# A change to a kernel

A Trainium2 kernel in Tile. Each change is traced through the code before it is run; then its result is given, and at the end why.

## The inputs

From the reference program:

~~~python
D_MODEL = 1024
BATCH = 1
SEQ = 256
DEPTH = 1
HG_HEADS = 4
HG_HEAD_K = 128
HG_HEAD_V = 128
HG_KEY = HG_HEADS * HG_HEAD_K
HG_VAL = HG_HEADS * HG_HEAD_V
GLA_HEADS = 4
GLA_HEAD_K = 64
GLA_HEAD_V = 128
GLA_KEY = GLA_HEADS * GLA_HEAD_K
GLA_VAL = GLA_HEADS * GLA_HEAD_V
GLA_GATE_RANK = 16
GLA_GATE_NORMALIZER = 16.0
MIX_WIDTH = HG_VAL + GLA_VAL
IN_SPLITS = (HG_KEY, HG_KEY, HG_VAL, HG_VAL, GLA_KEY, GLA_KEY, GLA_VAL, GLA_GATE_RANK, GLA_VAL)
IN_WIDTH = sum(IN_SPLITS)
CHUNK = 64
PEER_HEADS = 8
PEER_N_KEYS = 128
PEER_N_EXPERTS = PEER_N_KEYS * PEER_N_KEYS
PEER_QUERY_DIM = 256
PEER_HALF = PEER_QUERY_DIM // 2
PEER_TOPK = 16
PEER_BLOCK = 128
EPS = 1e-6
N_BRANCH = 4
BRANCH_W = D_MODEL // 2
DN_HEADS = 4
DN_DK = BRANCH_W // DN_HEADS
DN_DV = BRANCH_W // DN_HEADS
DN_CHUNK = 64
CONV_W = 4
GM_GROUPS = 4
GM_CH = BRANCH_W // GM_GROUPS
GM_CHUNK = 128
SW_HEADS = 8
SW_KV_HEADS = 2
SW_HD = BRANCH_W // SW_HEADS
SW_WINDOW = 128
SW_BLOCK = 128
MEM_LEN = 256
def setup_inputs(seed=0):
    out = dict(first_inputs(seed))
    for name, value in second_inputs(seed + 1).items():
        if name != "x":
            out[name + "_2"] = value
    return out
def setup_inputs(seed=0):
    import zlib
    import numpy as np
    out = dict(_drawn_inputs(seed))
    spreads = {}
    factors = {'hg_lower_logits': 4.292,
     'hg_norm_g': 3.03,
     'gla_norm_g': 2.877,
     'norm_mem_2': 6.334,
     'sinks_2': 120.897,
     'dn_norm_2': 4.532,
     'gm_norm_2': 8.0,
     'spatial_b_2': 5.462,
     'norm2_g': 2.878}
    for name, (base, spread) in spreads.items():
        noise = np.random.default_rng([zlib.crc32(name.encode()), seed]).standard_normal(out[name].shape)
        drawn = base * np.exp(spread * noise) if base else spread * noise
        out[name] = __import__('jax').numpy.asarray(drawn.astype(out[name].dtype))
    for name, factor in factors.items():
        out[name] = (out[name] * factor).astype(out[name].dtype)
    return out
~~~

## The kernel

This version passes the check below. Parts that the changes do not touch are left out, as marked.

~~~python
from contextlib import ExitStack
import numpy as np
import concourse.bass as bass
import concourse.tile as tile
from concourse import mybir
from concourse._compat import with_exitstack
F32 = mybir.dt.float32
F32R = mybir.dt.float32r
BF = mybir.dt.bfloat16
I32 = mybir.dt.int32
U32 = mybir.dt.uint32
AF = mybir.ActivationFunctionType
OP = mybir.AluOpType
AX = mybir.AxisListType
PSUM = bass.MemoryType.PSUM
P = 128
T = 256
NB = T // P
D = 1024
# ... lines 20 to 28 stand in the diff
LEVELS = (1, 2, 4, 8, 16, 32, 64)
C_N1, C_NP, C_NM, C_BG, C_HG, C_CW, C_SB = 0, 8, 16, 24, 26, 34, 82
C_END = 86
R_HN, R_GN, R_DN, R_AL, R_DT, R_SK = 0, 128, 256, 384, 388, 392
R_END = R_GM = 400
M_ID, M_TRI, M_LOW, M_UP = 0, 1, 2, 3
(G_IN, G_V, G_G, G_OUT, G_Q, G_V2, G_MEM, G_QKV, G_SWQ, G_XMQ, Z_GU, Z_GV, G_AGAIN, Z_GZ, Z_SW, Z_XM, Z_DN, G_GATE,
 G_O2, G_END) = (0, 3, 5, 7, 9, 10, 15, 17, 20, 21, 22, 23, 24, 29, 30, 31, 32, 33, 45, 47)
AGAIN = G_AGAIN - G_QKV
STREAM = (*range(10), 3, 4, *range(10, 22), *range(15, 20), *range(22, 40))
SPLIT = ((G_IN, G_Q), (Z_GU, G_AGAIN), (Z_GZ, G_END))
UP_B, UP_C, UP_M, UP_A = 0, 1, 2, 3
def run(*gens):
    live = list(gens)
    while live:
        for g in list(live):
            try:
                next(g)
            except StopIteration:
                live.remove(g)
def weave(main, fill, rate):
    due, more, i = 0.0, True, 0
    for waits in main:
        if waits is True:
            next(fill)
            yield
            continue
        due += rate(i) if callable(rate) else rate
        i += 1
        while more and due >= 1.0:
            due -= 1.0
            try:
                next(fill)
            except StopIteration:
                more = False
        yield
    yield from fill
def pace(main, step, fills, gap):
# ... lines 67 to 73 left out
    for waits in main:
        if waits is not True:
# ... lines 76 to 83 left out
def until(d, *keys):
    for _ in range(10000):
        if all(k in d for k in keys):
            return
        yield True
    raise KeyError(keys)
def chain(*gens):
    for g in gens:
        yield from g
@with_exitstack
def kernel_body(ctx, tc, I, out, dbg=None):
    nc = tc.nc
    dbg = dbg or {}
# ... lines 97 to 114 stand in the diff
        return t.rearrange("p (c n) -> p c n", c=2)
    def load_to(n, queue=nc.sync):
        while state["next"] < min(n, 4 * G_END):
            i = state["next"]
            raw[i] = slot(f"w{i}")
            queue.dma_start(out=raw[i], in_=I["wts"][4 * STREAM[i // 4] + i % 4])
            state["next"] += 1
    def cut(x, hi, lo, eng=None):
        S.copy(hi, x)
        (eng or V).tensor_tensor(out=lo, in0=x, in1=hi.bitcast(F32), op=OP.subtract)
# ... lines 125 to 131 stand in the diff
    def wt(g, c):
        i = 4 * g + c // 2
        load_to(i + 1 + state["depth"])
        cut_to(i + 1 + state["ahead"])
        return chunks(raw[i])[:, c % 2]
    def wt2(g, c):
        wt(g, c)
        return [p[:, c % 2] for p in parts[4 * g + c // 2]]
    xv = I["x"].rearrange("o (b p) d -> p (o b) d", p=P)
    xr = [slot(f"x{b}") for b in range(NB)]
    mats = cpool.tile([P, 4, P], F32, name="mats")
    ident, tri, low, up = [mats[:, i] for i in range(4)]
# ... lines 144 to 170 left out
    G.iota(iota16, pattern=[[1, 16]], base=0, channel_multiplier=0, allow_small_or_imprecise_dtypes=True)
    def bank(name, tag="pj"):
        return psum.tile([P, 512], F32, tag=tag, name=name)
    def bank4(name, tag="ps"):
        return bank(name, tag).rearrange("p (a b) -> p a b", b=P)
    def small(name, *shape, dt=F32, bufs=2):
        return work.tile([P, *shape], dt, tag=name, name=name, bufs=bufs)
    def rstd(ss, n, scale, name, eps=EPS):
        t = small(f"rsa{n}", n)
        V.tensor_scalar(t, ss, scale, eps, op0=OP.mult, op1=OP.add)
        r = small(f"rsb{n}", n)
        if state["pool"]:
            G.tensor_tensor(out=r, in0=t, in1=mhalf.to_broadcast([P, n]), op=OP.pow)
            return r
        ri, u = r.bitcast(I32), small(f"rsc{n}", n)
        V.tensor_single_scalar(ri, t.bitcast(I32), 1, op=OP.logical_shift_right)
        V.tensor_scalar(ri, ri, -1.0, float(0x5F3759DF), op0=OP.mult, op1=OP.add)
        for _ in range(3):
            V.scalar_tensor_tensor(u, r, -0.5, r, op0=OP.mult, op1=OP.mult)
# ... lines 190 to 196 stand in the diff
        S.activation(j[:, :width], x, AF.Square, accum_out=ss)
        return rstd(ss, 1, 1.0 / width, name)
    def rstd2(ss):
        t = small("rst2", 2)
        V.tensor_scalar(t[:, 0:1], ss[:, 0:1], ss[:, 1:2], EPS, op0=OP.add, op1=OP.add)
        G.tensor_tensor(out=t[:, 1:2], in0=t[:, 0:1], in1=mhalf, op=OP.pow)
        return t[:, 1:2]
    def halves_rstd(x, junk, adds, meanwhile=lambda: None):
        ss = small("ssh", 2)
        for nh in range(2):
            s = slice(nh * 512, (nh + 1) * 512)
            adds[nh](s)
            S.activation(junk[:, s], x[:, s], AF.Square, scale=D ** -0.5, accum_out=ss[:, nh:nh + 1])
# ... lines 210 to 212 left out
    def transposed(x, put, n=KC, scale=None):
        for h in range(n // 4):
            pt = bank4("pt")
            for c in range(4):
                cc = 4 * h + c
                if scale is None:
# ... lines 219 to 224 stand in the diff
    def put_into(dst):
        def put(h, pt):
            o = dst[:, 4 * h:4 * h + 4]
            if h % 2:
                V.tensor_copy(o, pt)
            else:
                S.copy(o, pt)
        return put
    def gained(o, pt, gain, h):
        V.tensor_tensor(out=o, in0=pt, in1=gain[:, 4 * h:4 * h + 4, None].to_broadcast([P, 4, P]), op=OP.mult)
    def mm3(ps, first, second, start, stop):
        (fh, fl), (sh, sl) = first, second
        TE.matmul(ps, fh, sh, start=start, stop=False)
        TE.matmul(ps, fh, sl, start=False, stop=False)
        TE.matmul(ps, fl, sh, start=False, stop=stop)
    def proj_tok(g, xT, name, n=KC, c0=0, w0=0):
        ps = bank(name)
        for c in range(n):
            x = xT(c0 + c)
            if isinstance(x, tuple):
# ... lines 245 to 250 stand in the diff
    def proj_chan(ps, g, cb, xT):
        s = slice(cb * P, (cb + 1) * P)
        for c in range(KC):
            x = xT(c)
            if isinstance(x, tuple):
# ... lines 256 to 269 stand in the diff
            t = xT[b][:, 4 * h:4 * h + 4]
            if b == 0:
                gained(t, pt, chan[:, C_N1:C_N1 + 8], h)
            else:
                for c in range(4):
                    S.activation(t[:, c], pt[:, c], AF.Copy, scale=chan[:, C_N1 + 4 * h + c:C_N1 + 4 * h + c + 1])
            cut(t, xh[h][:, :, tb], xl[h][:, :, tb])
        xs = scaled(xr[b], f"n1{b}")
        yield
        yield from transposed(xs, put)
    def xT_all(c):
        return xh[c // 4][:, c % 4], xl[c // 4][:, c % 4]
    def xT_of(b):
        def f(c):
            return tuple(t[c // 4][:, c % 4, b * P:(b + 1) * P] for t in (xh, xl))
        return f
# ... lines 286 to 288 left out
    gls_ = slot3("gls", 2 * KC, 16, F32R)
    gls = gls_[:, :KC], gls_[:, KC:]
    def bounds():
        V.tensor_tensor(out=lb[:, 0], in0=l0, in1=l1, op=OP.max)
        V.tensor_tensor(out=lb[:, 1], in0=l0, in1=lb[:, 0], op=OP.subtract)
        V.tensor_tensor(out=lb[:, 2], in0=l1, in1=lb[:, 0], op=OP.subtract)
        S.activation(lb[:, 1:3], lb[:, 1:3], AF.Exp)
        V.tensor_tensor(out=lb[:, 3], in0=lb[:, 1], in1=lb[:, 2], op=OP.add)
        V.reciprocal(lb[:, 4], lb[:, 3])
        V.tensor_tensor(out=fb, in0=lb[:, 2], in1=lb[:, 4], op=OP.mult)
        V.tensor_scalar(fb, fb, 0.5, None, op0=OP.mult)
        V.tensor_tensor(out=fa, in0=lb[:, 1], in1=lb[:, 4], op=OP.mult)
# ... lines 301 to 309 stand in the diff
        ps = bank(name)
        for j in range(2):
            proj_chan(ps[:, j * T:(j + 1) * T], g, 2 * hh + j, xT_all)
        return ps
    def by_block(ap, b):
        return ap.rearrange("p (j b t) -> p j b t", j=2, b=NB)[:, :, b]
    def front_chan():
        two = psum.tile([P, 2, 512], F32, tag="acc", bufs=1, name="hf")
        pss = [bank("hf"), bank("hf"), two[:, 0], two[:, 1]]
        for c in range(KC):
            for cb in range(4):
                mm3(pss[cb][:, :T], [w[:, cb * P:(cb + 1) * P] for w in wt2(G_IN, c)], xT_all(c), c == 0, c == KC - 1)
        for h in range(4):
            th = small("th", 512)[:, :T]
            S.activation(th, pss[h][:, :T], AF.Tanh, scale=0.5)
            for b in range(NB):
                t = th[:, b * P:(b + 1) * P]
# ... lines 327 to 333 stand in the diff
        glow = slot("glow")[:16, :T]
        V.tensor_copy(glow, ps[:16, :T])
        for hh in range(2):
            ps = chan_pair(G_IN + 1, hh, "hq")
            th = small("th", 512)
            S.activation(th, ps, AF.Tanh, scale=0.5)
            ph = slot("ph")[:, :512]
            S.activation(ph, ps, AF.Copy, scale=0.5)
            for b in range(NB):
                V.scalar_tensor_tensor(q1[b][:, 2 * hh:2 * hh + 2], by_block(th, b), 1.0, by_block(ph, b),
                                       op0=OP.add, op1=OP.mult)
# ... lines 345 to 360 left out
        ps = chan_pair(G_IN + 2, 0, "gq")
        for b in range(NB):
            S.activation(q1[b][:, 4:6], by_block(ps, b), AF.Copy, scale=64.0 ** -0.5)
        yield
        ps = chan_pair(G_IN + 2, 1, "gk")
        for b in range(NB):
            S.copy(k1[b][:, 4:6], by_block(ps, b))
        yield
    def gate_tok(dst, ps, gain):
        th = small("th", 512)
        S.activation(th, ps, AF.Tanh, scale=0.5)
        V.scalar_tensor_tensor(th, th, 1.0, ps, op0=OP.add, op1=OP.mult)
        V.tensor_tensor(out=dst, in0=th.rearrange("p (h d) -> p h d", h=4),
                        in1=gain[:, None, :].to_broadcast([P, 4, P]), op=OP.mult)
    def front_v(b):
        for half in range(2):
            if b == 0:
                ps = yield from proj_tok(G_V + half, xT_of(b), "v")
            else:
                ps = yield from proj_tok(G_V2 + half, lambda c: xT[b][:, c], "v")
            S.copy(v1[b][:, 4 * half:4 * half + 4], ps.rearrange("p (h d) -> p h d", h=4))
            yield
    def front_gate(b):
        for half in range(2):
            ps = yield from proj_tok(G_G + half, (lambda c: xT[b][:, c]) if b else xT_of(b), "g")
            gate_tok(og[b][:, 4 * half:4 * half + 4], ps, rows[:, (R_HN, R_GN)[half]:(R_HN, R_GN)[half] + P])
            yield
    s1 = slot3("s1", 8)
    G.memset(s1[:, 4:8], 0.0)
# ... lines 390 to 393 left out
        return v[:, :, :, 0], v[:, :, :, 1]
# ... lines 395 to 403 stand in the diff
        fill.memset(kl, 0.0)
        todo = []
        def scores(level, kt, qt):
            m = LEVELS[level - 1] if level else 0
            for i0, hs in ((0, (0, 1, 2, 3)), (4, (4, 6)), (6, (5, 7))):
                ps = bank4("lv")
                n = len(hs)
                ps, o = ps[:, :n], sc[:, i0:i0 + n]
# ... lines 412 to 417 left out
                for j, h in enumerate(hs):
                    t, p0, p1 = head_rows(h)
# ... lines 420 to 425 stand in the diff
                    V.copy_predicated(o, m.bitcast(I32), ps)
                else:
                    V.tensor_tensor(out=o, in0=ps, in1=m, op=OP.mult)
            todo.clear()
        scores(0, k, q)
        yield
        for m in LEVELS:
            sh = [P, 6, P // (2 * m), m]
            (p0, p1), (s0, _) = halves(pfx, m), halves(sfx, m)
            V.tensor_tensor(out=halves(ql, m)[1], in0=halves(q, m)[1], in1=p1, op=OP.mult)
# ... lines 436 to 440 left out
            for _ in range(lag):
                yield
            scores(1 + LEVELS.index(m), kl if m > 1 else k, ql)
# ... lines 444 to 447 left out
        if b + 1 < NB:
            V.tensor_tensor(out=kl, in0=k, in1=sfx, op=OP.mult)
        if b:
            V.tensor_tensor(out=ql, in0=q, in1=pfx, op=OP.mult)
        mx[b] = sc, ql, kl
        yield
    def mixer_state(b):
        _, ql, kl = mx[b]
        for g0, g1 in ((0, 4), (4, 6)):
            pt = bank4("kst_p")
            for t in range(g0, g1):
                TE.transpose(pt[:, t - g0], kl[:, t], ident)
            S.copy(ql[:, g0:g1], pt[:, :g1 - g0])
        yield
        for g in range(2):
            pt = bank4("st_p")
            for hh in range(4):
                t, p0, p1 = head_rows(4 * g + hh)
                TE.matmul(pt[p0:p1, hh], ql[:, t, p0:p1], v1[b][:, 4 * g + hh], start=True, stop=True)
# ... lines 467 to 471 left out
                    S.copy(s1[p0:p0 + 64, 4 + hh], pt[p0:p0 + 64, hh])
        yield
    def mixer_out(b):
        sc, ql, _ = mx[b]
        mix = slot("mix")
        ss = small("ss8", 8)
        pos = []
        for g in range(2):
            po = bank4("o1")
            pos.append(po)
            for hh in range(4):
                h = 4 * g + hh
# ... lines 484 to 489 stand in the diff
        for g, po in enumerate(pos):
            sq = small("th", 512).rearrange("p (a b) -> p a b", a=4)
            S.activation(sq, po, AF.Square)
            V.tensor_reduce(out=ss[:, 4 * g:4 * g + 4], in_=sq, axis=AX.X, op=OP.add)
            if b == 0:
                rs.append(rstd(ss[:, 4 * g:4 * g + 4], 4, 1.0 / P, "on"))
# ... lines 496 to 500 left out
        for g, (m, r) in enumerate(zip(mixes, rs)):
            if b or g:
                V.tensor_tensor(out=m, in0=pos[g], in1=og[b][:, 4 * g:4 * g + 4], op=OP.mult)
            V.tensor_tensor(out=m, in0=m, in1=r[:, :, None].to_broadcast([P, 4, P]), op=OP.mult)
        yield
        mixT = slot3("mixT", 8) if b else (slot3("mixh", 8, P, F32R), slot3("mixl", 8, P, F32R))
        yield
        def put(h, pt):
            cut(pt, *[t[:, 4 * h:4 * h + 4] for t in mixT])
        yield from transposed(mix, put_into(mixT) if b else put)
        for nh in range(2):
            ps = yield from proj_tok(G_OUT + nh, lambda c: mixT[:, c] if b else tuple(t[:, c] for t in mixT), "wo")
            o = xr[b][:, nh * 512:(nh + 1) * 512]
            V.tensor_tensor(out=o, in0=ps, in1=o, op=OP.add)
            if b == 0:
                if nh == 0:
                    hn[b], score["ss"] = slot("hn0"), small("ssh", 2)
                S.activation(hn[b][:, nh * 512:(nh + 1) * 512], o, AF.Square, scale=D ** -0.5,
                             accum_out=score["ss"][:, nh:nh + 1])
                load_to(4 * G_Q + 6 + 6 * nh)
            yield
        dump("h1", xr[b], lambda d: d[b * P:(b + 1) * P])
    idx = [cpool.tile([P, 8, 16], I32, name=f"idx{b}") for b in range(NB)]
    gw = [cpool.tile([P, 8, 16], F32, name=f"gw{b}") for b in range(NB)]
    act = cpool.tile([P, 8, 16], F32, name="act")
    hn, hnT, rowt, score = {}, {}, {}, {}
    def load_keys():
        rowt["n2"] = row(0, "row_n2")
        sk = [slot3(f"skT{i}", 8) for i in range(2)]
        for i in range(2):
            S.dma_start(out=sk[i], in_=I["skT"][:, i * 1024:(i + 1) * 1024].rearrange("p (h n) -> p h n", h=8))
        rowt["sk"] = sk
    def peer_norm(b):
# ... lines 534 to 541 left out
        hnT[b] = slot3(f"hnT{b}", 8)
        yield
        yield from transposed(hn[b], put_into(hnT[b]))
    def top8(src, vals, idxs, i):
        o = slice(8 * i, 8 * i + 8)
        if i:
            V.match_replace(out=src, in_to_replace=vals[:, 0:8], in_values=src, imm_value=-3.0e38)
        V.max(out=vals[:, o], in_=src)
        V.max_index(idxs[:, o], vals[:, o], src)
    def peer_scores(b, h):
        if b and (b, h // 4) not in score:
            score[b, h // 4] = slot3(f"score{h // 4}", 8)
        pq = bank("pq")
        for j in range(2):
            g, cb = divmod(2 * h + j, 4)
            proj_chan(pq[:, j * P:(j + 1) * P], G_Q + g + 2 * (g > 0), cb, lambda c: hnT[b][:, c])
            yield
        qT = small("qT", 2, P)
        S.copy(qT, pq[:, :2 * P].rearrange("p (j t) -> p j t", j=2))
        yield
# ... lines 562 to 565 left out
        s = score[b, h // 4][:, 2 * (h % 4):2 * (h % 4) + 2] if b else small("sc2", 2, P)
        S.copy(s, psc[:, :2])
        score[b, "of", h] = s[:, 0], s[:, 1]
        yield
    def first_scores():
        ps = [bank("pq"), bank("pq")]
# ... lines 572 to 579 left out
    routed = {}
    def peer_select(b, h):
# ... lines 582 to 590 left out
        V.tensor_tensor(out=cand, in0=tv[:, 0, :, None].to_broadcast([P, 16, 16]),
                        in1=tv[:, 1, None, :].to_broadcast([P, 16, 16]), op=OP.add)
# ... lines 593 to 610 left out
        first = (b, h) == (0, 0)
        if first:
# ... lines 613 to 615 left out
        nm, es, ex = small("nm", 1), small("es", 1), small("ex", 16)
        S.activation(nm, best[:, 0:1], AF.Copy, scale=-1.0)
        S.activation(ex, best, AF.Exp, bias=nm, accum_out=es)
        places(8 if first else 0, 16)
        routed[b, h] = True
        yield
        V.reciprocal(es, es)
# ... lines 623 to 683 stand in the diff
            V.tensor_tensor(out=x[:, s], in0=x[:, s], in1=a.rearrange("p a n -> p (a n)")[:, s], op=OP.add)
        def scale(s):
            V.scalar_tensor_tensor(x[:, s], x[:, s], r, nf[:, s], op0=OP.mult, op1=OP.mult)
        r = halves_rstd(x, junk, (add, add))
        cut_to(4 * Z_GV + 1, G)
# ... lines 689 to 696 stand in the diff
        hh2[b] = slot3(f"hh{b}", 8, P, F32R), slot3(f"hl{b}", 8, P, F32R)
        def put(h, pt):
# ... lines 699 to 705 stand in the diff
        yield
        V.scalar_tensor_tensor(xr[b], xr[b], r, rowt["nf"], op0=OP.mult, op1=OP.mult)
        dump("x2", xr[b], lambda d: d[b * P:(b + 1) * P])
        yield
    mk, mv = {}, {}
    def memory():
        memT = []
        for b in range(NB):
            t = slot(f"mem{b}")
            S.dma_start(out=t, in_=I["mem"].rearrange("o (b p) d -> p (o b) d", p=P)[:, b])
            memT.append(slot3(f"memT{b}", 8))
            def put(h, pt):
                gained(memT[b][:, 4 * h:4 * h + 4], pt, chan[:, C_NM:C_NM + 8], h)
# ... lines 719 to 735 left out
    def pre2(b):
        hT[b] = slot3(f"hT{b}", 8)
        def put(h, pt):
            s = slice(4 * h, 4 * h + 4)
            gained(hT[b][:, s], pt, chan[:, C_NP:C_NP + 8], h)
# ... lines 741 to 785 left out
        ps = bank("swk")
# ... lines 787 to 800 left out
        ps = bank(name)
# ... lines 802 to 826 left out
        V.tensor_tensor(out=z, in0=ba[:, 4:8], in1=rows[:, R_DT:R_DT + 4], op=OP.add)
        V.scalar_tensor_tensor(g, z, -1.0, z, op0=OP.mult, op1=OP.min)
        S.activation(g, g, AF.Exp)
        S.activation(g, g, AF.Ln, bias=one)
# ... lines 831 to 834 left out
        V.scalar_tensor_tensor(g, z, 0.0, g, op0=OP.max, op1=OP.add)
        V.scalar_tensor_tensor(g, g, -1.0, nea, op0=OP.mult, op1=OP.mult)
        V.tensor_scalar(beta, beta, 0.5, 0.5, op0=OP.mult, op1=OP.add)
        yield
        ps = bank4("gc")
# ... lines 840 to 846 left out
        V.tensor_tensor(out=ekd, in0=ps[:, 0, 4:8], in1=gc, op=OP.subtract)
        S.activation(egc, gc, AF.Exp)
        S.activation(ekd, ekd, AF.Exp)
        V.tensor_scalar(hb, beta, 0.5, None, op0=OP.mult)
# ... lines 851 to 856 left out
        S.activation(dL, dL, AF.Exp, scale=-1.0)
        yield
        V.scalar_tensor_tensor(nbe, beta, -1.0, egc, op0=OP.mult, op1=OP.mult)
        V.tensor_tensor(out=dT, in0=dT, in1=tri[:, None, :].to_broadcast([P, 4, P]), op=OP.mult)
        V.tensor_tensor(out=dL, in0=dL, in1=low[:, None, :].to_broadcast([P, 4, P]), op=OP.mult)
        return beta, egc, ekd, nbe, hb, dT, dL
    st = {}
    def deltanet(b):
# ... lines 865 to 867 left out
        X = slot3("X", 8)
# ... lines 869 to 871 left out
        ps = bank4("l2p")
# ... lines 873 to 897 left out
        pq = bank4("kq")
# ... lines 899 to 901 left out
        V.tensor_tensor(out=dT, in0=pq, in1=dT, op=OP.mult)
# ... lines 903 to 912 left out
        V.tensor_tensor(out=X[:, 4:8], in0=idb, in1=Lm, op=OP.subtract)
# ... lines 914 to 922 left out
        for i in range(2, 8):
# ... lines 924 to 934 left out
            lo, hi = [h_[:, 0:4] for h_ in halves(X, LEVELS[i - 1])][0], [h_[:, 4:8] for h_ in halves(X, LEVELS[i - 1])][1]
# ... lines 936 to 982 left out
        V.tensor_reduce(out=ss, in_=o[:, 4:8], axis=AX.X, op=OP.add)
# ... lines 984 to 1006 left out
    def branch_T(n, b, z=None):
# ... lines 1008 to 1010 left out
            V.tensor_tensor(out=y, in0=y, in1=B2[z, "of", b], op=OP.mult)
# ... lines 1012 to 1015 left out
        def put(h, pt):
            cut(pt, *parts_)
        yield from transposed(y, put, n=4)
# ... lines 1019 to 1035 left out
        ps = bank4("sp")
# ... lines 1037 to 1045 left out
    def sliding(b):
        yield from until(B2, ("swq", b))
        q = B2["swq", b]
        sc = slot3("sws", 8)
# ... lines 1050 to 1066 left out
        V.tensor_reduce(out=m, in_=sc, axis=AX.X, op=OP.max)
        V.scalar_tensor_tensor(m, m, sc_, sk, op0=OP.mult, op1=OP.max)
        V.tensor_scalar(nm, m, -1.0, None, op0=OP.mult)
        V.tensor_tensor(out=es, in0=sk, in1=m, op=OP.subtract)
# ... lines 1071 to 1076 left out
        V.tensor_tensor(out=su, in0=su, in1=es, op=OP.add)
# ... lines 1078 to 1102 left out
        V.tensor_tensor(out=y.rearrange("p (h d) -> p h d", h=8), in0=po.rearrange("p (h d) -> p h d", h=8),
                        in1=su[:, :, None].to_broadcast([P, 8, 64]), op=OP.mult)
# ... lines 1105 to 1141 left out
        V.tensor_tensor(out=y.rearrange("p (h d) -> p h d", h=4), in0=po,
                        in1=su[:, :, None].to_broadcast([P, 4, P]), op=OP.mult)
# ... lines 1144 to 1149 left out
        for nh in range(2):
# ... lines 1151 to 1158 left out
        for nh, b in order:
# ... lines 1160 to 1172 left out
    def finish_T(b):
        fin[b] = slot3(f"mh{b}", 8, P, F32R), slot3(f"ml{b}", 8, P, F32R)
        def put(h, pt):
            hi, lo = [t[:, 4 * h:4 * h + 4] for t in fin[b]]
            S.activation(hi, pt, AF.Copy, scale=0.5)
            V.scalar_tensor_tensor(lo, pt, 0.5, hi.bitcast(F32), op0=OP.mult, op1=OP.subtract)
# ... lines 1179 to 1183 left out
        for nh in range(2):
# ... lines 1185 to 1189 left out
            V.tensor_tensor(out=o[:, s], in0=ps, in1=rowt["np"][:, s], op=OP.mult)
            yield
        for nh in range(2):
# ... lines 1193 to 1196 left out
    def both(f, *a, **k):
        for b in range(NB):
            yield from f(*a, b, **k)
    n0, n1 = norm1(0), norm1(1)
    for g, n in ((n0, 0), (n1, 0), (n0, 0), (n1, 1), (n0, 1), (n1, 2), (n0, 3), (n1, 4)):
        next(g, None)
        cut_to(n)
    run(n0, n1)
    bounds()
    state.update(ahead=3, share=3)
    run(front_chan())
    half_gains = rows[:, :R_AL].rearrange("p (a b) -> p a b", b=P)
    V.tensor_scalar(half_gains, half_gains, 0.5, None, op0=OP.mult)
    state.update(depth=7, ahead=3)
    run(weave(chain(front_v(0), front_gate(0)), mixer_levels(0, 2), 1.0))
    state["depth"] = 0
    load_to(4 * G_Q + 2)
    load_keys()
    def front_rest():
        yield from front_gate(1)
        yield from front_v(1)
    rest = front_rest()
    def after(g, n, k):
        for h, m in ((g, n), (rest, k)):
            for _ in range(m):
                next(h, None)
    mo, pn = mixer_out(0), peer_norm(0)
    after(mo, 2, 2)
    run(mo)
    load_to(53)
    after(pn, 1, 2)
    run(pn)
# ... lines 1229 to 1235 stand in the diff
    def block2_consts():
        rowt["nf"] = row(1, "row_nf")
        wsm = [slot3(f"wsm{i}", 3, 264) for i in range(3)]
        for c in range(KC):
            S.dma_start(out=wsm[c // 3][:, c % 3], in_=I["w_small"][:, c * 264:(c + 1) * 264])
# ... lines 1241 to 1245 left out
        S.dma_start(out=swT, in_=I["swT"].rearrange("p (g t) -> p g t", g=4))
        V.tensor_tensor(out=swT, in0=swT, in1=tri[:, None, :].to_broadcast([P, 4, P]), op=OP.mult)
        B2["swT"] = swT
    def routes():
        for h in range(1, 8):
            if h == 4:
                state["scored"] = True
            yield from peer_scores(0, h)
            yield from peer_select(0, h)
        for h in range(8):
            yield from peer_select(1, h)
    def shadow():
        yield from rest
        yield from mixer_levels(1, 1)
        yield from mixer_out(1)
        yield from peer_norm(1)
        for h in range(8):
            yield from until(score, (0, "of", h))
            yield from peer_scores(1, h)
        yield from step(block2_consts)
        state["depth"] = 4
        yield from memory()
        yield from until(routed, ("out", 0))
        yield from pre2(0)
        yield from small_proj(0)
        yield from qkv(0)
        yield from q_proj(G_SWQ, "swq", 0)
        yield from q_proj(G_XMQ, "xmq", 0)
        state["depth"] = 0
        yield from deltanet(0)
# ... lines 1276 to 1291 stand in the diff
    state["ahead"] = -1
    lo, sp = last_out(1), chain(spatial_u(Z_GU, "gmu", [0]), spatial_u(Z_GV, "gmv", [0]))
    next(lo)
    for _ in range(4):
        next(sp)
    next(lo)
    for _ in range(2):
        next(sp)
    run(lo, sp)
    state.update(depth=4, ahead=3)
    run(spatial_u(Z_GU, "gmu", [1]))
    run(spatial_u(Z_GV, "gmv", [1]))
    def tail_main():
# ... lines 1305 to 1317 left out
        for waits in merge(3):
            yield waits
            i += waits is not True
# ... lines 1321 to 1325 left out
        yield from both(branch_T, UP_C, z="zsw")
        yield from memory_attn(1)
        yield from both(branch_T, UP_M, z="zxm")
# ... lines 1329 to 1333 left out
        yield from both(branch_T, UP_A, z="zdn")
# ... lines 1335 to 1339 left out
def pack(inputs):
    a = {k: np.asarray(v) for k, v in inputs.items()}
    f = np.float32
    def tiles(w):
# ... lines 1344 to 1349 left out
    hq, hf, hi, hg, gq, gk, gv, gl, gg = [w[:, o[i]:o[i + 1]] for i in range(9)]
    o = np.concatenate([[0], np.cumsum([1536, 512, 4, 4, 1024, 512, 512, 128, 128, 512, 512, 512, 4096])])
    dq, dz, db, da, guv, gz, sq, sk, sv, sz, xq, xz, gt = [w2[:, o[i]:o[i + 1]] for i in range(13)]
    main = np.concatenate([hf, hq, gq, gk, hi, gv, hg, gg], 1)
# ... lines 1354 to 1373 left out
    gains = np.stack([a["norm2_g"][0], a["norm_f_g"], a["norm_post_2"][0]])
    i = np.arange(P)
    eye = np.eye(P, dtype=f)
    tri = (i[:, None] <= i[None, :]).astype(f)
    low = (i[:, None] > i[None, :]).astype(f)
    mats = np.stack([eye, tri, low, low.T], 1)
    x = i[:, None] ^ i[None, :]
    lv = [(x >= m) & (x < 2 * m) & (i[:, None] < i[None, :]) for m in LEVELS]
    lvl = np.stack(lv, 1).astype(f)
    skT = a["peer_sub_keys"][0].reshape(16, P, P).transpose(2, 0, 1).reshape(P, 16 * P)
    swT = a["spatial_w_2"][0].transpose(2, 0, 1).reshape(P, 4 * P)
# ... lines 1385 to 1398 stand in the diff
        aps[name] = nc.dram_tensor(f"in_{name}_dram", v.shape, mybir.dt.from_np(v.dtype),
                                   kind="ExternalInput").ap()
    out = nc.dram_tensor("out_0_dram", (1, T, D), F32, kind="ExternalOutput").ap()
# ... lines 1402 to 1405 left out
~~~

## The check

Each version is built for the chip and then run in the instruction-level simulator with its race detector on. The run must end, and the outputs must be finite and agree with the reference within bounds. A version can fail by a data race, a semaphore race, a deadlock, NaN or inf, wrong values, a read of memory that it has not written, or a refusal by the build. The simulator fills memory that was never written with NaN and refuses most reads of bytes that still belong to an earlier tile. Tile gives a tile its slot at its first write; tiles of one tag take their slots in the order in which the code first writes them, while other ready work may be reordered; a deadlock over slots is found when the kernel is built.

## Change 1, to the kernel above

~~~diff
--- before.py
+++ after.py
@@ -20,9 +20,10 @@
 KC = D // P
 EPS = 1e-6
 NEG = -1.0e30
-AHEAD = 5
-LAG = 12
-N_SLOT = 45
+AHEAD, LAG = (3, 4), (2, 3)
+N_SLOT, N_PAIR = 28, 6
+N_EARLY, N_LATE = 8, 4
+SLOT_US = 2.7
 ZW = 7.0
 SHARE, AH, LAST = 2, 2, 4
 SC_OF = (0, 1, 2, 3, 4, 6, 5, 7)
@@ -97,18 +98,33 @@
     V, S, G, TE = nc.vector, nc.scalar, nc.gpsimd, nc.tensor
     cpool = ctx.enter_context(tc.tile_pool(name="consts", bufs=1))
     big = ctx.enter_context(tc.tile_pool(name="big", bufs=N_SLOT))
+    pairs = ctx.enter_context(tc.tile_pool(name="pairs", bufs=N_PAIR))
     work = ctx.enter_context(tc.tile_pool(name="work", bufs=2))
     psum = ctx.enter_context(tc.tile_pool(name="psum", bufs=3, space=PSUM))
+    first, late = ctx.enter_context(ExitStack()), {}
+    early = first.enter_context(tc.tile_pool(name="early", bufs=N_EARLY))
     ctx.enter_context(tc.manual_schedule())
     def slot(name, dt=F32):
         return big.tile([P, 1024], dt, tag="slot", name=name)
     def slot3(name, n, w=P, dt=F32):
         return slot(name, dt)[:, :n * w].rearrange("p (a b) -> p a b", b=w)
+    def early3(name, n, w=P, dt=F32):
+        t = early.tile([P, 1024], dt, tag="early", name=name)
+        return t[:, :n * w].rearrange("p (a b) -> p a b", b=w)
+    turn = {"at": 0, "ring": N_PAIR}
+    def pair(name, dt=F32):
+        k = turn["at"] % turn["ring"]
+        turn["at"] += 1
+        return (pairs if k < N_PAIR else late["pairs"]).tile([P, 2048], dt, tag="pair", name=name)
+    def more_pairs():
+        first.close()
+        late["pairs"] = ctx.enter_context(tc.tile_pool(name="late", bufs=N_LATE))
+        turn.update(at=N_PAIR, ring=N_PAIR + N_LATE)
     def dump(name, ap, view):
         if name in dbg:
             nc.sync.dma_start(out=view(dbg[name]), in_=ap)
     raw, parts = {}, {}
-    state = {"next": 0, "cut": 0, "depth": 8, "ahead": 8, "share": 2}
+    state = {"next": 0, "cut": 0, "depth": 8, "ahead": N_PAIR - 2, "share": 2}
     def is_split(i):
         return any(4 * a <= i < 4 * b for a, b in SPLIT)
     def chunks(t):
@@ -125,7 +141,11 @@
     def cut_to(n, eng=None):
         for i in range(state["cut"], min(n, state["next"])):
             if is_split(i):
-                hi, lo = slot(f"wh{i}", F32R), slot(f"wl{i}", F32R)
+                if i // 4 in (Z_GV, G_O2 + 1):
+                    hi, lo = slot(f"wh{i}", F32R), slot(f"wl{i}", F32R)
+                else:
+                    wp = pair(f"wp{i}", F32R)
+                    hi, lo = wp[:, :1024], wp[:, 1024:]
                 cut(raw[i], hi, lo, eng or (G if state["pool"] and i % state["share"] == 0 else V))
                 parts[i] = chunks(hi), chunks(lo)
         state["cut"] = max(state["cut"], min(n, state["next"]))
@@ -190,7 +210,9 @@
             V.tensor_tensor(out=u, in0=u, in1=t, op=OP.mult)
             V.scalar_tensor_tensor(r, u, 1.5, r, op0=OP.add, op1=OP.mult)
         return r
-    state["pool"] = True
+    state.update(pool=True, pe=0.0)
+    def pe(us):
+        state["pe"] += us
     def row_rstd(x, width, name, junk=None):
         ss = small("ss", 1)
         j = slot(f"{name}_sq") if junk is None else junk
@@ -219,6 +241,7 @@
                     TE.transpose(pt[:, c], x[:, cc * P:(cc + 1) * P], ident)
                 else:
                     TE.matmul(pt[:, c], x[:, cc * P:(cc + 1) * P], scale, start=True, stop=True)
+            pe(1.1)
             yield
             put(h, pt)
         yield
@@ -245,6 +268,7 @@
                 mm3(ps, x, wt2(g, w0 + c), c == 0, c == n - 1)
             else:
                 TE.matmul(ps, x, wt(g, w0 + c), start=c == 0, stop=c == n - 1)
+                pe(0.9)
             if c % 2:
                 yield
         return ps
@@ -256,14 +280,15 @@
                 mm3(ps, [w[:, s] for w in wt2(g, c)], x, c == 0, c == KC - 1)
             else:
                 TE.matmul(ps, wt(g, c)[:, s], x, start=c == 0, stop=c == KC - 1)
+                pe(0.244)
     def scaled(x, name):
         xs = slot(f"{name}_s")
         r = row_rstd(x, D, name, xs)
         V.tensor_scalar(xs, x, r, None, op0=OP.mult)
         return xs
-    xT = [slot3(f"xT{b}", 8) for b in range(NB)]
     xh = [slot3(f"xh{i}", 4, T, F32R) for i in range(2)]
     xl = [slot3(f"xl{i}", 4, T, F32R) for i in range(2)]
+    xT = [early3(f"xT{b}", 8) for b in range(NB)]
     def norm1(b):
         tb = slice(b * P, (b + 1) * P)
         def put(h, pt):
@@ -301,9 +326,9 @@
         V.tensor_tensor(out=fa, in0=fa, in1=fb, op=OP.add)
         V.tensor_scalar(nfb, fb, -1.0, None, op0=OP.mult)
         cut(w_glow, gls[0], gls[1])
-    q1 = [slot3(f"q1{b}", 6) for b in range(NB)]
-    k1 = [slot3(f"k1{b}", 6) for b in range(NB)]
-    f1 = [slot3(f"f1{b}", 6) for b in range(NB)]
+    q1 = [early3(f"q1{b}", 6) for b in range(NB)]
+    k1 = [early3(f"k1{b}", 6) for b in range(NB)]
+    f1 = [early3(f"f1{b}", 6) for b in range(NB)]
     v1 = [slot3(f"v1{b}", 8) for b in range(NB)]
     og = [slot3(f"og{b}", 8) for b in range(NB)]
     def chan_pair(g, hh, name):
@@ -327,7 +352,7 @@
                 V.tensor_scalar(f1[b][:, h], t, fb[:, h:h + 1], fa[:, h:h + 1], op0=OP.mult, op1=OP.add)
                 V.tensor_scalar(k1[b][:, h], t, nfb[:, h:h + 1], fb[:, h:h + 1], op0=OP.mult, op1=OP.add)
         yield
-        state["ahead"] = 8
+        state["ahead"] = N_PAIR - 2
         ps = bank("glow")
         for c in range(KC):
             mm3(ps[:16, :T], [w[:, c] for w in gls], xT_all(c), c == 0, c == KC - 1)
@@ -395,9 +420,8 @@
     mx = {}
     def mixer_levels(b, lag):
         q, k, pfx = q1[b], k1[b], f1[b]
-        sc = slot3("sc", 8)
-        sfx = slot3("sfx", 6)
-        ql, kl = slot3("ql", 6), slot3("kl", 6)
+        new = early3 if b else slot3
+        sc, sfx, ql, kl = new("sc", 8), new("sfx", 6), new("ql", 6), new("kl", 6)
         fill = G if b == 0 else V
         fill.memset(sfx, 1.0)
         fill.memset(ql, 0.0)
@@ -420,6 +444,7 @@
                     q_ = halves(qt[p0:p1, t:t + 1], m)[1][:, 0] if m else qt[p0:p1, t]
                     TE.matmul(ps[:, j], kt[p0:p1, t], q_, start=True, stop=True)
                 todo.append((level, o, mask, ps))
+            pe(1.6)
         def place():
             for level, o, m, ps in todo:
                 if level:
@@ -484,6 +509,10 @@
                 TE.matmul(po[:, hh], sc[:, SC_OF[h]], v1[b][:, h], start=True, stop=not b)
                 if b:
                     TE.matmul(po[:, hh], ql[:, head_rows(h)[0]], s1[:, h], start=False, stop=True)
+                    pe(0.5)
+        if b:
+            more_pairs()
+            state["late"] = 1
         yield
         mixes = [mix[:, 512 * g:512 * g + 512].rearrange("p (a b) -> p a b", a=4) for g in range(2)]
         rs = []
@@ -623,61 +652,84 @@
         V.tensor_scalar(gw[b][:, h], ex, es, None, op0=OP.mult)
         routed[b, h, "w"] = True
         yield
-    def gather(table, b, h, s):
-        t = slot(table)
-        G.indirect_dma_start(out=t, out_offset=None, in_=I[table][0],
+    def gather(b, h, s):
+        t = pair("uv")
+        G.indirect_dma_start(out=t, out_offset=None, in_=I["peer_uv"],
                              in_offset=bass.IndirectOffsetOnAxis(ap=idx[b][:, h, s:s + 1], axis=0))
         return t
     acc = {}
+    all_slots = [(b, h, s) for b in range(NB) for h in range(8) for s in range(16)]
+    def on_dve(b, h, s):
+        if b and h == 0 and s < 2 or b == NB - 1 and h == 7 and s >= 8:
+            return s % 2 == 0 or h == 0
+        return s % 5 == 4
     def peer():
-        slots = [(b, h, s) for b in range(NB) for h in range(8) for s in range(16)]
-        todo = []
-        for n in range(len(slots) + LAG):
-            if n < len(slots):
-                todo.append(("u", *slots[n]))
-            if n >= LAG:
-                todo.append(("v", *slots[n - LAG]))
-        tiles = {}
-        tiles = {}
-        for i in range(len(todo) + AHEAD):
-            state["left"] = len(todo) + AHEAD - i
-            if i < len(todo):
-                k, b, h, s = todo[i]
-                if k == "u":
-                    yield from until(routed, (b, h))
-                tiles[i] = gather("peer_" + k, b, h, s)
-            if i < AHEAD:
-                continue
-            k, b, h, s = todo[i - AHEAD]
-            t = tiles.pop(i - AHEAD)
-            if k == "u":
+        n = len(all_slots)
+        on_pe = [[x for x in all_slots if x[0] == b and not on_dve(*x)] for b in range(NB)]
+        tiles, wv, dg = {}, {}, {}
+        dots = diags = sums = 0
+        for i in range(n + AHEAD[1] + LAG[1]):
+            ahead, lag = AHEAD[state["late"]], LAG[state["late"]]
+            state["left"] = n + ahead + lag - i
+            if i < n:
+                yield from until(routed, all_slots[i][:2])
+                tiles[i] = gather(*all_slots[i])
+            while dots < min(n, i - ahead + 1):
+                b, h, s = all_slots[dots]
+                t = tiles[dots][:, :D]
                 V.scalar_tensor_tensor(t, t, 1.0, hn[b], op0=OP.mult, op1=OP.mult,
                                        accum_out=act[:, h, s:s + 1])
-                if s % 8 == 7:
-                    yield from until(routed, (b, h, "w"))
-                    sl = slice(s - 7, s + 1)
-                    ge = small("ge", 8)
-                    S.activation(ge, act[:, h, sl], AF.Gelu)
-                    V.tensor_tensor(out=gw[b][:, h, sl], in0=gw[b][:, h, sl], in1=ge, op=OP.mult)
-            else:
-                if h == 0 and s == 0:
-                    acc[b] = psum.tile([P, 2, 512], F32, tag="acc", bufs=1, name=f"acc{b}")
-                if b == NB - 1 and h == 7 and s >= 8 and s % 2 == 0:
-                    V.scalar_tensor_tensor(xr[b], t, gw[b][:, h, s:s + 1], xr[b], op0=OP.mult, op1=OP.add)
+                yield from until(routed, (b, h, "w"))
+                ge, wv[dots] = small("ge", 1), small("wv", 1, bufs=6)
+                S.activation(ge, act[:, h, s:s + 1], AF.Gelu)
+                S.activation(wv[dots], ge, AF.Copy, scale=gw[b][:, h, s:s + 1])
+                dots += 1
+            while diags < min(dots, i - ahead - lag + 3):
+                if not on_dve(*all_slots[diags]):
+                    dg[diags] = small("dg", P, bufs=3)
+                    S.activation(dg[diags], ident, AF.Copy, scale=wv[diags])
+                diags += 1
+            while sums < min(diags, i - ahead - lag + 1):
+                b, h, s = x = all_slots[sums]
+                t = tiles.pop(sums)[:, D:]
+                if on_dve(*x):
+                    V.scalar_tensor_tensor(xr[b], t, wv[sums], xr[b], op0=OP.mult, op1=OP.add)
                 else:
-                    dg = small("dg", P, bufs=3)
-                    S.activation(dg, ident, AF.Copy, scale=gw[b][:, h, s:s + 1])
+                    if x == on_pe[b][0]:
+                        acc[b] = psum.tile([P, 2, 512], F32, tag="acc", bufs=1, name=f"acc{b}")
                     for nh in range(2):
-                        TE.matmul(acc[b][:, nh], dg, t[:, nh * 512:(nh + 1) * 512],
-                                  start=h == 0 and s == 0, stop=h == 7 and s == 15)
+                        TE.matmul(acc[b][:, nh], dg[sums], t[:, nh * 512:(nh + 1) * 512],
+                                  start=x == on_pe[b][0], stop=x == on_pe[b][-1])
+                    pe(1.8)
                 if b == NB - 1 and h == 7 and 8 <= s < 12:
                     load_to(4 * Z_GU + 2 * (s - 7), S)
-                    if s == 9:
-                        routed["gu"] = True
-                if h == 7 and s == 15 and b + 1 < NB:
-                    run(peer_out(b))
-                    routed["out", b] = True
-            yield
+                if b and h == 0 and s == 1:
+                    run(peer_out(b - 1))
+                    routed["out", b - 1] = True
+                sums += 1
+            if n <= i < n + 4:
+                cut_to(4 * Z_GU + 1 + i - n, G if i % 2 else V)
+            yield
+    def gathers(main, routes, rate, others):
+        credit, due, i = 0.0, 0.0, 0
+        for waits in main:
+            if waits is True:
+                if next(routes, True) is True:
+                    next(others)
+                continue
+            due += rate(i)
+            i += 1
+            while due >= 1.0:
+                due -= 1.0
+                next(routes, None)
+            credit = min(credit + SLOT_US, 2 * SLOT_US) - state["pe"]
+            state["pe"] = 0.0
+            while credit > 0 and state["left"] > LAST:
+                if next(others, True) is True:
+                    break
+                credit -= max(state["pe"], 0.6)
+                state["pe"] = 0.0
+        yield from others
     def last_out(b):
         x, junk, a, nf = xr[b], hn[b], acc[b], rowt["nf"]
         def add(s):
@@ -689,8 +741,8 @@
         yield
         r2 = halves_rstd(x, junk, (scale, scale), lambda: cut_to(4 * Z_GV + 2, V))
         dump("x2", x, lambda d: d[b * P:(b + 1) * P])
-        dg = small("dg", P, bufs=3)
-        V.tensor_scalar(dg, ident, r2, None, op0=OP.mult)
+        dr = small("dg", P, bufs=3)
+        V.tensor_scalar(dr, ident, r2, None, op0=OP.mult)
         cut_to(4 * Z_GV + 4, G)
         yield
         hT[b] = slot3(f"hT{b}", 8)
@@ -699,7 +751,7 @@
             s = slice(4 * h, 4 * h + 4)
             gained(hT[b][:, s], pt, chan[:, C_NP:C_NP + 8], h)
             cut(hT[b][:, s], *[t[:, s] for t in hh2[b]])
-        yield from transposed(x, put, scale=dg)
+        yield from transposed(x, put, scale=dr)
     def peer_out(b):
         V.tensor_tensor(out=xr[b], in0=xr[b], in1=acc[b].rearrange("p a n -> p (a n)"), op=OP.add)
         r = row_rstd(xr[b], D, "nf")
@@ -1229,7 +1281,7 @@
     first_scores()
     run(peer_select(0, 0), mixer_state(0))
     load_to(54)
-    state["pool"] = False
+    state.update(pool=False, ahead=0)
     def step(f, *a):
         f(*a)
         yield
@@ -1276,16 +1328,8 @@
         yield from sliding(0)
         yield from memory_attn(0)
         pre2_cut(0)
-        yield from until(routed, "gu")
-        yield
-        for i in range(4):
-            cut_to(4 * Z_GU + 1 + i)
-            yield
-    def rate_routes(i):
-        return 1.0 if i < 11 else 0.31
-    def rate_shadow(i):
-        return 0.0 if state["left"] <= LAST else 1.0 if i < 14 else 0.3 if i < 75 else 0.5 if i < 500 else 1.0
-    run(weave(weave(peer(), routes(), rate_routes), shadow(), rate_shadow))
+    state["late"] = 0
+    run(gathers(peer(), routes(), lambda i: 1.2 if i < 10 else 0.6, shadow()))
     state["pool"] = True
     rowt["gm"] = slot("row_gm")[:, :512]
     state["share"] = SHARE
@@ -1385,14 +1429,14 @@
     r = {
         "x": a["x"], "mats": mats, "chan": chan, "rows": rows, "gains": gains, "lvl": lvl, "wts": np.concatenate(wts),
         "w_glow": kmajor(gl), "gla_w_gate_up": a["gla_w_gate_up"], "skT": skT, "swT": swT,
-        "peer_u": a["peer_u"], "peer_v": a["peer_v"], "mem": a["mem_2"],
+        "peer_uv": np.concatenate([a["peer_u"][0], a["peer_v"][0]], 1), "mem": a["mem_2"],
         "w_small": kmajor(np.concatenate([sk, sv, db, da], 1)),
     }
     return {k: np.ascontiguousarray(v) for k, v in r.items()}
 def kernel(**inputs):
     import concourse.bacc as _bacc
     from concourse.bass_utils import run_bass_kernel_spmd as _run
-    nc = _bacc.Bacc("TRN2", target_bir_lowering=False, num_devices=1)
+    nc = _bacc.Bacc("TRN2", target_bir_lowering=False, num_devices=1, dynamic_dma_scratch_size=4096)
     arrays, aps = {}, {}
     for name, v in pack(inputs).items():
         arrays[f"in_{name}_dram"] = v
~~~

### Trace

1. The hunks, in the diff's order.
 - Constants: `N_SLOT` 45 to 28; `N_PAIR` 6; `N_EARLY` 8; `N_LATE` 4; AHEAD and LAG become tuples.
 - Pools: `pairs` (8 KiB tiles), `early` (4 KiB), and `late` (8 KiB), which opens after `early` closes. Initial `ahead` goes from 8 to 4.
 - `cut_to`: hi/lo weight parts move from tag "slot" to tag "pair", except for Z_GV and G_O2+1.
 - `pe(...)` calls: Python bookkeeping only.
 - `xT`, `q1`, `k1`, `f1`, and block 1's `sc, sfx, ql, kl`, move to `early`.
 - `mixer_out(1)`: calls `more_pairs()` and sets `late` to 1.
 - `gather`/`peer`: one gather of 2048 floats from `peer_uv`, with new `wv`, one-column `ge`, and `dg` per slot.
 - `gathers` replaces the nested weaves; `dg` is renamed `dr` in `last_out`.
 - `ahead=0` before the gathers; the "gu" wait is removed.
 - `peer_uv` is concatenated in `pack`; the DMA scratch is 4096.

2. Space. Old slots: 45 × 4096 = 184320 B per partition. New: 28 × 4096 = 114688, plus 6 × 8192 = 49152, plus 8 × 4096 = 32768, which is 196608. Growth is 12288 B. The Trainium skill gives a 16 KiB descriptor scratch; 4096 in its place returns 12288. `wv` adds six small tiles. `late` is 4 × 8192 = 32768, equal to `early`. The whole total cannot be formed, but the large terms cancel.

3. Early tag. First writers are xT0, xT1, and the two each of f1, k1 and q1: eight tiles for eight buffers. Block 1 then adds sfx, ql, kl, sc. `shadow` runs `yield from rest` before `mixer_levels(1, 1)`, so xT1's last reads precede them, and block 0's q1, k1, f1 end in `mixer_levels(0, 2)`. Is any early tile touched after `first.close()`? `more_pairs()` stands after the last matmuls on `sc` and `ql` in `mixer_out(1)`; the rest of that function reads `pos`, `og`, `mix`. This closes.

4. Pairs in the gathers. With (3, 2), before gather i the sums are done through i-6, so i-5..i-1 plus i are six tiles, equal to N_PAIR. With (4, 3) eight are live out of ten. The last trip is i = 256+7-1 = 262, and sums reach 256. At i = 256..259 the Z_GU parts take four more: at i = 259, tiles 253..255 and four parts make seven. Their raws come first: sum 248 occurs at i = 255 and calls `load_to(90)`, sum 249 at i = 256 calls `load_to(92)`, and the cut of tile 88 is also at 256.

5. Pairs in `chan_pair(G_IN + 1, ...)`. Parts 4..7 are read in four passes. With `ahead` 4, the first pass at i = 7 runs `cut_to(12)`, so parts 8..11 are asked for while 4..7 are live: eight against six. Is that a cycle? Part 10 waits for part 4's last read, in the hh=1 pass. Those matmuls need parts 4..7 and an "hq" bank; with three "pj" buffers, hq0 and hq1 take the banks of earlier "pj" tiles, whose reads were emitted before these cuts. TensorE can finish without the blocked ACT copy, so this wait drains.

6. Slot tag, now 28. The load calls are not in the diff: `load_to(4 * G_Q + 2)` is 38; inside `mixer_out(0)`, `load_to(4 * G_Q + 6 + 6 * nh)` is 42 and 48; then `load_to(53)`. Every raw still comes from `raw[i] = slot(f"w{i}")`, so raws 0..52 have their first writes before `run(pn)`.

7. Which raws can be free by then? `front_gate(1)` reads G_G through `wt`, i = 20..27. `rest` has been advanced by `after(mo, 2, 2)` and `after(pn, 1, 2)`: four steps. `proj_tok` yields after each odd c, so four steps cover c = 0..7 of half 0, i = 20..23. Raws 24..27 have their readers later, in `shadow`. For b = 1, `mixer_out` reads `proj_tok(G_OUT + nh, lambda c: mixT[:, c] ...)` through `wt`, which returns `chunks(raw[i])` for i = 28..35. These too are still needed. Raws 36..39 and 48..52 are G_Q weights read by the scores; 40..47 are G_V2, read by `front_v(1)` inside `rest`.

8. Raws held at that point: 24..52, which is 29 tiles, already above 28. Other "slot" tiles are also live:
 - xr, two.
 - v1[0], ql and kl, read by the later `mixer_state(0)`.
 - s1, memset earlier.
 - row_n2 and two skT tiles from `load_keys()`.
 - hn0.

 That is 10 more, 39, and `hnT0` makes 40. With 45 slots this fits even with q1[1], k1[1], f1[1] and xT1 beside it: 44. The old size thus agrees with the count.

9. Can the waits drain? `hnT0` is first written by `put_into(hnT[b])` in `run(pn)`, after raw 52 in code order, and tiles of one tag are first written in that order. So `hnT0` cannot get a slot until raws 38..52 all have one. Before raw 38: raws 24..37 (14) plus the ten others are 24, once mix and mixh/mixl are released. Four slots remain, so raws 38..41 fit, and raw 42 waits. What would release one?
 - Raws 36..39 need `first_scores` or `peer_scores`, which read `hnT[0]`.
 - hn0 needs the gather dot products, which wait on `routed`, which comes from those scores.
 - skT needs the scores as well; ql, kl and v1[0] need `mixer_state(0)`, emitted after `first_scores`.
 - Raws 28..35 need `mixer_out(1)`, whose own `mix` is a later tile of the tag.

10. Could reordering help by running `rest` early? Its half-0 result goes to `og[1]`, a slot tile after `hnT0`, and its next "pj" banks come after the two "pq" banks of `first_scores`, which wait on `hnT0`. Even granting the four G_G raws 24..27, four more slots reach raw 45, with 46..52 still before `hnT0`. Granting G_V2's eight raws as well gives 39 - 12 = 27 plus `hnT0`, exactly 28, but this needs those matmuls to overtake the "pq" banks of the same tag, and `front_v(1)` follows `gate_tok`, whose `og[1]` precedes. The bank order closes that route.

11. Correction to step 5's tone: that over-subscription drains because its readers are independent of the writer. Step 9's is the opposite case, since the readers that would free a raw depend on a tile queued behind the raws.

12. Remaining places. `dr` avoids nothing but a name clash. Gather offsets index `peer_uv` rows of 2048 floats, matching the pair tile's width. `wv` has six buffers against at most four between dot and sum. No fault there.

13. Weighing. The slot cycle at raws 42..52 against `hnT0` holds on every schedule that keeps tag order, and it arises before the gathers begin. The parts and early tiles left the tag, but the raws prefetched under 45 slots did not, and their count was not lowered. The forecast is that the build finds a deadlock over "slot".

Verdict before the run: it deadlocks (chance of passing: 9 in 100).

### Result

The version deadlocked.

~~~text
DeadlockException: Deadlock detected!
Tile w42_1129 (needed by I-1130, InstDMACopy from kernel.py::136) is waiting for a slot of tag 'slot' of pool 'big' (bufs=28); all of that tag's slots are held by hn0_1088, kl_665, ql_664, row_n2_993, s1_132, skT0_995, skT1_996, v10_128, w24_768, w25_779, w26_808, w27_839, w28_850, w29_879, w30_890, w31_924, w32_946, w33_961, w34_972, w35_987, w36_989, w37_991, w38_1091, w39_1093, w40_1095, w41_1097, x0_75, x1_76.
If the tiles on a line above must be live at the same time, raise bufs= for their tag or give some of them another tag.
  line 1446, in kernel: with tile.TileContext(nc) as tc:
~~~

## Trying a fix

Step 9 found it: `w42`, refused among 28 held slots, stands before `hnT0`; the held `w24` to `w41` and ten others need later readers. The prefetch calls must stop earlier, and `routes()` must not demand raws 40 to 59 before `rest` and `mixer_out(1)` release theirs.

~~~diff
--- before.py
+++ after.py
@@ -547,5 +547,5 @@
                 S.activation(hn[b][:, nh * 512:(nh + 1) * 512], o, AF.Square, scale=D ** -0.5,
                              accum_out=score["ss"][:, nh:nh + 1])
-                load_to(4 * G_Q + 6 + 6 * nh)
+                load_to(4 * G_Q + 2 + 2 * nh)
             yield
         dump("h1", xr[b], lambda d: d[b * P:(b + 1) * P])
@@ -1276,10 +1276,9 @@
     after(mo, 2, 2)
     run(mo)
-    load_to(53)
     after(pn, 1, 2)
     run(pn)
     first_scores()
     run(peer_select(0, 0), mixer_state(0))
-    load_to(54)
+    load_to(42)
     state.update(pool=False, ahead=0)
     def step(f, *a):
@@ -1301,5 +1300,8 @@
     def routes():
         for h in range(1, 8):
+            if h == 2:
+                yield from until(routed, "rest")
             if h == 4:
+                yield from until(routed, "mixed")
                 state["scored"] = True
             yield from peer_scores(0, h)
@@ -1309,6 +1311,8 @@
     def shadow():
         yield from rest
+        routed["rest"] = True
         yield from mixer_levels(1, 1)
         yield from mixer_out(1)
+        routed["mixed"] = True
         yield from peer_norm(1)
         for h in range(8):
~~~

At `hnT0` the live slots are raws 24 to 39, ten others and itself: 27. With raws 40 and 41 and `og1` the count is again 27. Head 2 then brings it to 26, and heads 4 to 7 wait until raws 28 to 35 are released, peaking near 27. Left-out slot tiles, the PSUM bank order, the space total and the later memory phase remain unproved, so the chance is moderate. Chance of passing: 57 in 100.

The patched version deadlocked.

~~~text
DeadlockException: Deadlock detected!
Tile psc_1784 (needed by I-1785, InstMatmult from kernel.py::594) is waiting for a slot of tag 'ps' of pool 'psum' (bufs=3); all of that tag's slots are held by lv_1746, lv_1751, lv_1754.
If the tiles on a line above must be live at the same time, raise bufs= for their tag or give some of them another tag.
  line 1450, in kernel: with tile.TileContext(nc) as tc:
~~~

### A second try, on top of the first

The run shows that the first fault, the wait of `w42`, is gone. A second one that it hid now shows, over tag `ps` of pool `psum`. Three `lv` tiles are held: one `scores` call takes three, and `todo` keeps them for `place()`. The call of `place()` is left out, but likely lies beyond a yield. When `peer()` waits in `until(routed, ...)`, `gathers` advances only `routes()`. So `psc` and the VectorE work of `peer_select`, which needs it, likely come before the placing that frees an `lv` bank: VectorE waits for `psc`, and `psc` for VectorE. The replaced `weave` calls stepped both generators on a wait. A repair must keep every `psc` out of `mixer_levels(1, 1)`: head 1 before it, head 2 after it. Gates at those two places need no further bank.

~~~diff
--- before.py
+++ after.py
@@ -1301,5 +1301,5 @@
         for h in range(1, 8):
             if h == 2:
-                yield from until(routed, "rest")
+                yield from until(routed, "levels")
             if h == 4:
                 yield from until(routed, "mixed")
@@ -1311,6 +1311,7 @@
     def shadow():
         yield from rest
-        routed["rest"] = True
+        yield from until(score, (0, "of", 1))
         yield from mixer_levels(1, 1)
+        routed["levels"] = True
         yield from mixer_out(1)
         routed["mixed"] = True
~~~

No `psc` can now be written between a `scores` call and its `place()`. The two gates cannot wait on each other, since head 1 needs nothing of `shadow`. In `mixer_out(1)` two `o1` banks and one `psc` make three, the size of the tag. Slot counts stay at most 27 at the places counted for the first try, by the printed lines. The risks are left-out holders of banks or slots in the later phases, and the untested space total. Chance of passing: 56 in 100.

The patched version passed the check.

The pass confirms that the slot cycle and the bank cycle are gone for the check; nothing was run on a chip. The gates keep apart parts of `routes()` and `shadow()` that the change let interleave, and none was tested alone. The `psc` wait may stem from the first try's gate, not be hidden; where `place()` is called was guessed, since those lines are left out. The second try's "must keep every `psc` out" is stricter than the bank rule, which asks only that the reader that frees an `lv` bank not stand behind a `psc` that needs that bank. Two readings are wrong: `gathers` also calls `next(others)` if `routes()` waits, and the outer `weave` stepped `shadow()` only at its rate.

## Why change 1 failed

The deciding rule is the check's own: tiles of one tag are first written in code order, so `hnT0` cannot pass the raws asked for before it. Before the change, 45 buffers covered the 44 tiles that step 8 counts.

By the second try's reading, which the message supports only as far as the three held `lv` banks, the second deadlock has the same form in PSUM. A bank is freed only after its tile's last use, here its last reader. If all of that tag's banks are held and their last readers are queued behind work that needs one more bank of the same tag, neither can go on. The printed lines do not show whether the two `weave` calls alone kept those banks apart, since the calls of `place()` are left out.

On a chip. The build stops while the instructions are being ordered, so no program exists and nothing reaches a chip.

The trace in hindsight. Steps 6 to 9 decided the first deadlock. The trace did not weigh the PSUM banks of tag `ps` when `gathers` replaced the two `weave` calls; the run after the first try stopped there.

Step 12 is false in "`dr` avoids nothing but a name clash": `dg` in `peer` and `dg` in `last_out` are locals of separate functions, so there was no clash. Step 1 is false in calling the `pe(...)` calls "Python bookkeeping only": `gathers` reads `state["pe"]` to choose how far it steps `others`, so they also set the code order.

Step 9 leans on left-out lines of `first_scores` for what frees `skT` and the G_Q raws; the holder list agrees with it. The result settles step 5's doubt. The patched version also built and ran with the pools of step 2 and the pair tiles of step 4 unchanged, so their sizes sufficed there.

To carry over. When a change shrinks a shared tile tag, recount every prefetch into that tag up to the first write of the tile that its readers need: the tiles, held or prefetched, that cannot be released before that write, plus that tile, must fit the new `bufs`. When generators are interleaved anew, count too the PSUM banks that one of them holds across a yield.
